# A change to a kernel

A Trainium2 kernel in raw Bass. Each change is traced through the code before it is run; then its result is given, and at the end why.

## The inputs

From the reference program:

~~~python
D_MODEL = 1024
BATCH = 1
SEQ = 256
DEPTH = 1
D_MIX = 2 * D_MODEL
ML_HEADS = 4
ML_DV = D_MODEL // ML_HEADS
ML_DQK = ML_DV // 2
ML_QK = ML_HEADS * ML_DQK
ML_WIDTH = ML_HEADS * ML_DV
SSM_WIDTH = D_MIX - ML_WIDTH
SSM_HEADDIM = 64
SSM_HEADS = SSM_WIDTH // SSM_HEADDIM
SSM_GROUPS = 4
SSM_STATE = 128
SSM_CONV_DIM = SSM_WIDTH + 2 * SSM_GROUPS * SSM_STATE
CONV_K = 5
CHUNK = 128
N_EXPERTS = 64
TOP_K = 8
N_EXPERT_GROUPS = 8
TOPK_GROUPS = 4
D_EXPERT = D_MODEL // 4
ROUTED_SCALE = 2.5
MOE_BLOCK = 512
LN_EPS = 1e-5
RMS_EPS = 1e-5
ALPHA = (2 * DEPTH) ** 0.25
BETA = (8 * DEPTH) ** -0.25
IN_SIZES = (ML_QK, ML_QK, ML_WIDTH, ML_WIDTH, 2 * ML_HEADS, 2 * ML_HEADS, SSM_WIDTH, SSM_CONV_DIM, 2 * SSM_HEADS)
IN_SCALES = (D_MODEL ** -0.5,) * 8 + (0.1 * D_MODEL ** -0.5,)
IN_SPLITS = tuple(int(s) for s in np.cumsum(IN_SIZES)[:-1])
D_IN_PROJ = sum(IN_SIZES)
kernel_name = 'hymba_mlstm_mamba2_moe_encoder_block'
~~~

The reference program's inputs, by name, type and shape:

~~~text
x: float32 [1, 256, 1024]
w_in: float32 [1, 1024, 6192]
ml_i_bias: float32 [1, 8]
ml_f_bias: float32 [1, 8]
ml_norm_w: float32 [1, 1024]
conv_w: float32 [1, 5, 2048]
conv_b: float32 [1, 2048]
dt_bias: float32 [1, 32]
a_log: float32 [1, 32]
d_skip: float32 [1, 16]
ssm_norm_w: float32 [1, 1024]
w_out: float32 [1, 2048, 1024]
ln1_g: float32 [1, 1024]
ln1_b: float32 [1, 1024]
w_router: float32 [1, 1024, 64]
router_bias: float32 [1, 64]
w_exp_gate: float32 [1, 64, 1024, 256]
w_exp_up: float32 [1, 64, 1024, 256]
w_exp_down: float32 [1, 64, 256, 1024]
w_sh_gate: float32 [1, 1024, 256]
w_sh_up: float32 [1, 1024, 256]
w_sh_down: float32 [1, 256, 1024]
ln2_g: float32 [1, 1024]
ln2_b: float32 [1, 1024]
~~~

## The kernel

This version passes the check below. Parts that the changes do not touch are left out, as marked.

~~~python
from contextlib import ExitStack
import concourse.bass as bass
from concourse import mybir
F32 = mybir.dt.float32
F32R = mybir.dt.float32r
BF16 = mybir.dt.bfloat16
I32 = mybir.dt.int32
ALU = mybir.AluOpType
ACT = mybir.ActivationFunctionType
AX_X = mybir.AxisListType.X
P = 128
D = 1024
S = 256
T = S // P
KD = D // P
H = 4
DV = D // H
# ... lines 18 to 25 left out
E = 64
# ... lines 27 to 29 left out
FE = D // 4
# ... lines 31 to 33 left out
R = P // 2
# ... lines 35 to 40 left out
KIB = 256
O_RING = 0
O_XT = 72 * KIB
O_XPAD = 80 * KIB
O_XBC = O_XPAD + CT * (S + 4)
O_V = O_XBC + CT * S
O_QK = O_V + T * H * (DV + 1)
O_ST = O_QK + 8 * KIB
# ... lines 49 to 62 left out
UNIT = 8 * KIB
CUNITS = 12
# ... lines 65 to 73 left out
STATIC_B = STATIC // 2
PER = 3
RJ = 8
LOOP0 = 5
EXTRA = 2
NARROW = 68
NJ = 144
PARTS = 3
PLACES = 20
PAIRED_FROM = 6
WHOLE_FROM = 10
SHARED_B = 10
SQUARES_AFTER = 1
SPLIT_K = 10
# ... lines 88 to 93 stand in the diff
    with ctx:
        def sem(name):
            return ctx.enter_context(nc.semaphore(name))
        def small(name, shape, dt=F32):
# ... lines 98 to 103 left out
        def at(off, *dims, rows=P):
# ... lines 105 to 107 left out
            v = arena[0:rows, off:off + n]
            if len(dims) == 2:
                v = v.rearrange("p (a b) -> p a b", a=dims[0])
            elif len(dims) == 3:
                v = v.rearrange("p (a b c) -> p a b c", a=dims[0], b=dims[1])
            return v
        bank = [ctx.enter_context(nc.psum_tensor(f"bank{i}", [P, 512], F32)) for i in range(8)]
        xT = at(O_XT, KD, S)
        unit = [at(O_RING + i * UNIT, UNIT) for i in range(RING_U)]
        PLACE_AT = [*[O_RING + i * UNIT for i in range(12)], *[O_W + i * UNIT for i in range(8)]]
        place = [at(o, UNIT) for o in PLACE_AT]
        assert len(place) == PLACES and UNIT == KD * 256 == 2 * D
# ... lines 120 to 122 left out
        xdt = at(O_XPAD, 2, T, D)
        ln1 = at(O_XPAD, 2, D)
# ... lines 125 to 127 left out
        osig = at(O_Z, T, D)
# ... lines 129 to 134 left out
        rows = [at(o, 2, 4, S) for o in (O_RING + 64 * KIB, O_XBC)]
# ... lines 136 to 171 left out
        y_hi = rounded("y_hi", O_ST, D)
        y_lo = rounded("y_lo", O_ST + D, D)
# ... lines 174 to 184 left out
        onehotT = [rounded(f"onehotT{i}", O_QK + 896 + 2 * T * NJ + i * 256, T, P) for i in range(2)]
        h_part = [nc.alloc_sbuf_tensor_at(f"h_part{i}", [P, T, D], BF16,
# ... lines 187 to 193 left out
        phhT = at(o_mo + 2 * P + 2 * FE, 2, P)
# ... lines 195 to 205 left out
        zb = small("zb", [P, P], BF16)
# ... lines 207 to 216 left out
        stat = small("stat", [P, 8, 6])
        mv = small("mv", [P, 8, 2])
        vv = small("vv", [P, 5, 16])
# ... lines 220 to 223 left out
        before = small("before", [P, P], BF16)
# ... lines 225 to 238 left out
        s_late = sem("s_late")
        s_ln2 = sem("s_ln2")
        s_xin = sem("s_xin")
        s_out = sem("s_out")
# ... lines 243 to 249 stand in the diff
        jobs_ready = sem("jobs_ready")
        prefix_ready = sem("prefix_ready")
        prefix_read = sem("prefix_read")
        perm_ready = sem("perm_ready")
# ... lines 254 to 309 left out
        slotT_read = sem("slotT_read")
        gu_ready = sem("gu_ready")
        silu_done = sem("silu_done")
        hidden_ready = sem("hidden_ready")
# ... lines 314 to 324 stand in the diff
        CPAIR, VSTEP, OSTEP, ZSTEP = 1, 13, 17, 21
        ZROWS = ((ZSTEP, ZSTEP + 1), (ZSTEP + 2,), (ZSTEP + 3,), ())
        ZUNIT = ZSTEP - CPAIR
        M_COL, M_COL2, M_ST, M_CB, M_XS, M_Y, M_SQ, M_H = 0, 1, 2, 6, 10, 14, 18, 20
        MIXED = ((SPLIT_K // 2 + 1, SPLIT_K // 2 + 1), (SPLIT_K // 2 + 2, SPLIT_K // 2 + 3))
        assert MIXED[1][1] == OUNITS
        SRC = {(d, t): [b for b, (bd, _, bt, _) in enumerate(BLOCKS) if (bd, bt) == (d, t)]
               for d in range(2) for t in range(T)}
        FIRST_LOADS = STATIC + RJ * LOOP0 + EXTRA
        FIRST_B = STATIC_B + PER * LOOP0 + EXTRA // 2 + T
        TURN_LOADS = 2 * RJ
        TURN_B = 2 * PER
        assert FIRST_B % 2 == 1
# ... lines 338 to 347 left out
        assert len(BATCHES) == FIRST_B and len(TURN) == TURN_B
        def shared(b, turn):
            return b - SHARED_B if turn is None and SHARED_B <= b < SHARED_B + T else None
        def routed(b, turn):
            if turn is not None:
                return turn * TURN_B + (FIRST_B - T + b)
            return b - min(max(b - SHARED_B, 0), T)
        def column(b, turn):
            if turn is None and b < FIRST_B:
                return BATCHES[b][1]
            if turn is None:
                return TURN[b - FIRST_B][1]
# ... lines 360 to 365 stand in the diff
            return TURN[(b if turn is not None else b - FIRST_B) % TURN_B][2]
        def loads_of(b, turn):
            w = width(b, turn)
            if shared(b, turn):
                return []
            if closes(b, turn) or (turn is None and b < PAIRED_FROM):
                return [[(part, q)] for part in range(PARTS) for q in range(w)]
            if turn is not None or b < WHOLE_FROM:
                return [[(0, q), (1, q)] for q in range(w)] + [[(2, q)] for q in range(w)]
            return [[(part, q) for part in range(PARTS)] for q in range(w)]
# ... lines 376 to 378 left out
        for turn, batches in ((None, FIRST_B), (0, TURN_B)):
            if turn is not None:
                before_turns = [fills[:], signals[:]]
            for b in range(batches):
                order[turn is None, b] = []
                for whole in loads_of(b, turn):
                    for i, third in enumerate(whole):
                        at_c = c % PLACES
                        if i == 0 or PLACE_AT[at_c] != PLACE_AT[at_c - 1] + UNIT:
                            first = at_c
                            signals[first] += 1
                            order[turn is None, b].append([])
                        order[turn is None, b][-1].append(third)
                        spot[(turn is None, b) + third] = (at_c, fills[at_c], first, signals[first])
                        fills[at_c] += 1
                        c += 1
        for part in range(PARTS):
            spot[True, SHARED_B + 1, part, 0] = spot[True, SHARED_B, part, 0]
        turn_fills, turn_signals = [[n - m for n, m in zip(x, y)] for x, y in zip((fills, signals), before_turns)]
        def home(b, turn, part, q):
            return spot[turn is None, b, part, q][0]
        def uses(b, turn, part, q):
            i, n, _, _ = spot[turn is None, b, part, q]
            return n if turn is None else turn * turn_fills[i] + n
        def signal(b, turn, part, q):
            return full[spot[turn is None, b, part, q][2]]
        def landed(b, turn, part, q):
            _, _, i, n = spot[turn is None, b, part, q]
            return n * 16 if turn is None else (turn * turn_signals[i] + n) * 16
        LN2_AT, RESULT = c % PLACES, (c + 1) % PLACES
        ln2 = place[LN2_AT].rearrange("p (i n) -> p i n", i=2)
        ytmp = place[RESULT].rearrange("p (t n) -> p t n", t=T)
# ... lines 411 to 413 left out
        def _(sp):
            for i in range(FIRST):
                k = slice(i * KD // FIRST, (i + 1) * KD // FIRST)
                sp.dma_start(wgi[:, k], a["wgi"][:, k]).then_inc(s_gatew[i], 16)
            sp.dma_start(unit[0][:, 0:UNIT // 2], a["wc"][0][:, 0:UNIT // 2]).then_inc(s_first, 16)
            sp.dma_start(unit[0][:, UNIT // 2:], a["wc"][0][:, UNIT // 2:]).then_inc(unit_full[0], 16)
            for u in range(1, UNITS):
                if u == 2:
                    sp.dma_start(ident[:], a["ident"]).then_inc(s_ident, 16)
                if u == CONV_AT:
                    sp.dma_start(at(O_CW, CT * TAPS), a["convw"]).then_inc(s_conv, 16)
                    sp.dma_start(convb[:], a["convb"]).then_inc(s_conv, 16)
                if u >= RING_U:
                    sp.wait_ge(proj_ready, u - RING_U + 2)
                if u < CUNITS:
                    src = a["wc"][u]
                elif u < ZUNIT:
                    src = a["wn"][u - CUNITS]
                elif u < CUNITS + RUNITS:
                    src = a["wc"][CUNITS + u - ZUNIT]
                else:
                    c = (u - CUNITS - RUNITS) * UNIT
                    src = a["wo"][:, c:c + UNIT]
                sp.dma_start(unit[u % RING_U], src).then_inc(unit_full[u % RING_U], 16)
            number = [sp.alloc_register(f"number{q}") for q in range(4)]
            def third(e, part):
                src = a["we"][e] if isinstance(e, int) else a["we"][bass.ds(e, 1)].rearrange("o p n -> (o p) n")
                return src[:, part * UNIT:(part + 1) * UNIT]
            def load_first(c):
                b, part, q = c // 6, c % 6 // 2, c % 2
                i = home(b, None, part, q)
                sp.dma_start(place[i], third(2 * b + q, part)).then_inc(signal(b, None, part, q), 16)
            def load_batch(b, turn):
                w = width(b, turn)
                jobs = []
                for q in range(0 if shared(b, turn) is not None else w):
                    c = column(b, turn) + q
                    sp.reg_load(number[q], eid[0:1, c:c + 1] if turn is None else eid[0:1, bass.ds(c, 1)])
# ... lines 452 to 458 stand in the diff
                            sp.wait_ge(free[home(b, turn, p, q)], uses(b, turn, p, q))
                    src = a["ws"]
                    if shared(b, turn) is None:
                        src = a["we"][bass.ds(jobs[q], 1)].rearrange("o p n -> (o p) n")
                    sp.dma_start(at(PLACE_AT[home(b, turn, part, q)], n * UNIT),
# ... lines 464 to 479 stand in the diff
            sp.wait_ge(ssm_ready, 3)
            load_first(14)
            sp.wait_ge(ssm_ready, 4)
            load_first(13)
            sp.wait_ge(decay_exp, FAMS * NB)
            load_first(15)
            sp.wait_ge(y_ready, 1)
            load_first(16)
            for u in range(4):
                sp.wait_ge(mix_used, u + 1)
                load_first(u)
            load_first(12)
            sp.wait_ge(y_ssm, G)
            load_first(17)
            sp.wait_ge(mix_used, 5)
            load_first(4)
            sp.wait_ge(mix_used, OUNITS)
            for u in range(5, RING_U):
                load_first(u)
            sp.wait_ge(h_ready, 2 * T)
            load_first(10)
            sp.wait_ge(logit_ready, T)
            load_first(9)
            sp.wait_ge(misc_ready, M_H + 4)
            sp.wait_ge(h_rest0, 2 * T)
            sp.wait_ge(h_part2, 3)
            load_first(11)
            sp.wait_ge(table_ready, 1)
            for b in range(STATIC_B, FIRST_B):
                load_batch(b, None)
            n_turns = sp.value_load(rounds[0:1, 0:1], min_val=1, max_val=6)
            with sp.Fori(0, n_turns) as j:
                for b in range(TURN_B):
                    load_batch(b, j)
# ... lines 514 to 522 stand in the diff
            nc.gpsimd.memset(xpad[:, :, 0:2], 0.0).then_inc(pads_ready, 1)
            nc.gpsimd.memset(xpad[:, :, S + 2:S + 4], 0.0).then_inc(pads_ready, 1)
            nc.gpsimd.memset(zb[:], 0.0).then_inc(pads_ready, 1)
            nc.gpsimd.memset(onesb[:], 1.0).then_inc(pads_ready, 1)
# ... lines 527 to 531 left out
            pool.dma_start(nrm, a["nrm"].to_broadcast([P, D])).then_inc(s_vec, 16)
# ... lines 533 to 537 left out
            def decay_rows(fam):
                i = ROWS_AT[fam]
                r0 = ML0 if fam == 0 else 4 * (fam - 1)
                pool.dma_start(rows[i], rows_hbm[:, :, r0:r0 + 4, :].to_broadcast([P, 2, 4, S])
                               ).then_inc(rows_full[i], 16)
                pool.wait_ge(rows_full[i], 16 * ROWS_AT[:fam + 1].count(i))
                for d, t in ((0, 0), (0, 1), (1, 0), (1, 1)):
                    c = rows[i][:, d, :, t * P:(t + 1) * P]
# ... lines 546 to 555 left out
            pool.dma_start(at(O_ST, T * D), a["x"]).then_inc(s_xin, 16)
# ... lines 557 to 560 left out
            pool.dma_start(at(O_XPAD, 2 * D), a["ln"][:, 0:2 * D].to_broadcast([P, 2 * D])).then_inc(s_late, 16)
# ... lines 562 to 569 left out
            def rest(t, c, count):
                pool.wait_ge(h_part0, count)
                nc.gpsimd.tensor_tensor(h_rest[:, t, c], h[:, t, c], h_part[0][:, t, c], ALU.subtract
                                        ).then_inc(h_rest0, 1)
            def third_part(t, c, count):
                pool.wait_ge(h_part1, count)
                nc.gpsimd.tensor_tensor(h_part[2][:, t, c], h_rest[:, t, c], h_part[1][:, t, c], ALU.subtract
                                        ).then_inc(h_part2, 1)
            halves = [slice(0, 512), slice(512, D)]
# ... lines 579 to 587 left out
            def pool_link(ins):
                ins.then_inc(s_pool, 1)
# ... lines 590 to 602 left out
        def _(pe):
# ... lines 604 to 642 left out
            for n in range(CPAIR + 4, CPAIR + 8):
                project_unit(n)
                if n == CPAIR + 4:
                    pe.wait_ge(s_ident, 16)
                    pe.wait_ge(em_ready, 1)
                    ps = misc(M_COL)
# ... lines 649 to 653 left out
                    ps = misc(M_COL2)
# ... lines 655 to 660 left out
            for hd in range(H):
                ps = misc(M_ST + hd)
# ... lines 663 to 671 left out
            for g in range(G):
                ps = misc(M_CB + g)
# ... lines 674 to 678 left out
            for m in range(4):
                ps = misc(M_XS + m)
# ... lines 681 to 706 left out
            for g in range(G):
# ... lines 708 to 718 left out
                for c in range(2):
                    ps = bank[6 + g % 2][:, c * S:(c + 1) * S]
                    for d, s, first, last in ((0, 0, True, False), (0, 1, False, False),
                                              (1, 0, False, False), (1, 1, False, True)):
                        for i in range(2):
# ... lines 724 to 732 left out
                            mm = nc.tensor.matmul(to, xdt[:, d, s, col:col + HP], mv_w, start=first, stop=last,
                                                  skip_group_check=True)
                mm.then_inc(ssm_ready, 1)
            def y_transpose(m):
                if m == 0:
                    pe.wait_ge(y_ready, 1)
                ps = misc(M_Y + m)
# ... lines 740 to 764 left out
            for k in range(SPLIT_K):
# ... lines 766 to 769 left out
                if k == SQUARES_AFTER:
                    pe.wait_ge(ones_ready, 1)
                    pe.wait_ge(sq_sum, G)
                    for m in range(2):
                        ps = misc(M_SQ + m)
# ... lines 775 to 782 left out
            def transposes(t):
                for half in range(2):
                    pe.wait_ge(h_ready, 2 * t + half + 1)
                    ps = misc(M_H + 2 * t + half)
# ... lines 787 to 841 left out
            def job_tables():
                pe.wait_ge(perm_ready, 1)
                pe.wait_ge(tokT_read, 1)
# ... lines 845 to 851 left out
            def gate_tables():
                pe.wait_ge(tokT_read, 2)
# ... lines 854 to 857 left out
            def gather(v, half):
                for k in range(4 * half, 4 * half + 4):
                    for t in range(T):
                        for i in range(3):
                            mm = nc.tensor.matmul(bank[1 + half][:, (k % 4) * P:(k % 4 + 1) * P],
                                                  h_part[i][:, t, k * P:(k + 1) * P], onehotb[v][:, t, :],
                                                  start=(t == 0 and i == 0), stop=(t == T - 1 and i == 2))
                mm.then_inc(gather_ready, 1)
            def gather_all(t, half):
                for k in range(4 * half, 4 * half + 4):
                    for i in range(3):
                        mm = nc.tensor.matmul(bank[1 + half][:, (k % 4) * P:(k % 4 + 1) * P],
# ... lines 870 to 881 stand in the diff
            gather(0, 0)
            prefixes()
            gather(0, 1)
            token_tables()
            def batch(b, turn, v):
                p = b if turn is None else turn * TURN_B + (FIRST_B + b)
                n = routed(b, turn)
# ... lines 889 to 894 stand in the diff
                rows = [slice(q * m, (q + 1) * m) for q in range(w)]
                def gather_next():
                    t_next = shared(b + 1, turn)
# ... lines 898 to 900 left out
                    if first:
# ... lines 902 to 904 left out
                    for half in range(2):
                        if half == 1 and not first:
                            pe.wait_ge(ylo_ready, n * 2 - 1)
# ... lines 908 to 910 left out
                            gather_all(t_next, half)
                if not first:
                    gather_next()
# ... lines 914 to 922 stand in the diff
                        job_tables()
                    for q in range(w):
                        mm = nc.tensor.matmul(bank[0][rows[q], :], hc[v][:, k, rows[q]],
                                              place[at_q[part][q]][:, c:c + 512],
                                              start=(k == 0), stop=(k == KD - 1))
                        if k % 4 == 3 and t_all != 0:
                            mm.then_inc(free[at_q[part][q]], 1)
                    if k == 4 and t_all is None:
                        if not first:
# ... lines 932 to 939 left out
                        cols = slice(c, c + w) if turn is None else bass.ds(c, w)
# ... lines 941 to 944 left out
                if t_all == 0:
                    mm.then_inc(sh_gu, 1)
                if scatters:
                    pe.wait_ge(ylo_ready, n * 2)
# ... lines 949 to 955 stand in the diff
                    gather_next()
                    gate_tables()
                    pe.wait_ge(gathered, 3)
                if t_all is None:
                    pe.wait_ge(slotT_read, n + 1)
                else:
                    pe.wait_ge(gathered, p * 2 + 3)
                pe.wait_ge(hidden_ready, p + 1)
                for f in range(2):
# ... lines 965 to 1012 stand in the diff
                k = slice(i * KD // FIRST, (i + 1) * KD // FIRST)
                act.dma_start(xT[:, k], a["xT"][:, k]).then_inc(s_gatew[i], 16)
            act.dma_start(rc[:], a["rc"]).then_inc(s_rc, 16)
# ... lines 1016 to 1019 left out
            def evac(n, dst, src, scale=1.0, func=ACT.Copy):
                act.wait_ge(proj_ready, n + 1)
                nc.scalar.activation(dst, src, func, scale=scale).then_inc(proj_evac, 1)
# ... lines 1023 to 1028 left out
            def decay_exps(fam, first=0, end=NB):
                for b, (d, s, t, diag) in list(enumerate(BLOCKS))[first:end]:
# ... lines 1031 to 1036 left out
                    for j in range(4):
                        ps = bank[2 + n % 2][:, j * P:(j + 1) * P]
                        hd = SH + j if fam == 0 else 4 * (fam - 1) + j
                        row = rows[ROWS_AT[fam]][:, d, j, t * P:(t + 1) * P]
                        if diag and d != t:
                            row = masked[ROWS_AT[fam]][:, d, j, :]
                        ex = nc.scalar.activation(ps, row, ACT.Exp,
# ... lines 1044 to 1073 left out
            nc.scalar.activation(vv[:, 1, 0:8], vv[:, 0, 0:8], ACT.Sqrt).then_inc(sqrt_done, 1)
# ... lines 1075 to 1102 left out
            def roots(c, count):
                act.wait_ge(var_ready, count)
                nc.scalar.activation(vv[:, 1, c], vv[:, 0, c], ACT.Sqrt)
                nc.scalar.activation(vv[:, 2, c], vv[:, 0, c], ACT.Copy, scale=-0.5).then_inc(sqrt_done, 1)
# ... lines 1107 to 1111 left out
            def first_part_of(t, c, count):
                act.wait_ge(h_ready, count)
                nc.scalar.activation(h_part[0][:, t, c], h[:, t, c], ACT.Copy).then_inc(h_part0, 1)
            def second_part_of(t, c, count):
                act.wait_ge(h_rest0, count)
                nc.scalar.activation(h_part[1][:, t, c], h_rest[:, t, c], ACT.Copy).then_inc(h_part1, 1)
# ... lines 1118 to 1131 left out
            def gather_copy(n, v, half):
                act.wait_ge(gather_ready, n)
                nc.scalar.activation(hc[v][:, 4 * half:4 * half + 4, :],
                                     bank[1 + half][:, :].rearrange("p (k c) -> p k c", k=4), ACT.Copy
# ... lines 1136 to 1139 left out
            nc.scalar.activation(rkT[0:E, :], bank[3][0:E, 0:S], ACT.Copy).then_inc(tokT_read, 1)
            nc.scalar.activation(gateT, bank[3][0:E, S:2 * S], ACT.Copy).then_inc(tokT_read, 1)
            def expert_batch(b, turn, v):
                p = b if turn is None else turn * TURN_B + (FIRST_B + b)
                q = width(b, turn) - 1
                n = routed(b, turn)
                first = turn is None and b == 0
                if not first:
# ... lines 1148 to 1151 left out
                else:
                    act.wait_ge(free[home(b, turn, 1, q)], uses(b, turn, 1, q) + 1)
                if not first:
                    act.wait_ge(hidden_ready, p)
                nc.scalar.activation(psg, bank[0][:, 0:FE], ACT.Silu).then_inc(silu_done, 1)
                if first:
                    gather_copy(3, 1, 0)
                    gather_copy(4, 1, 1)
                    act.wait_ge(rank_table, 2)
                    nc.scalar.activation(gateJ, bank[5][:, 0:T * NJ].rearrange("p (t q) -> p t q", t=T), ACT.Copy
                                         ).then_inc(gate_table, 1)
                if shared(b, turn) is not None:
# ... lines 1164 to 1171 stand in the diff
            with act.Fori(0, n_turns) as j:
                for b in range(TURN_B):
                    expert_batch(b, j, (FIRST_B + b) % 2)
            roots(slice(0, T), 4)
        @block.vector
        def _(dve):
            V = nc.vector
            chain = [0]
            def link(ins):
                ins.then_inc(s_dve, 1)
# ... lines 1182 to 1219 left out
            V.tensor_tensor(g_m, row_t, g_x, ALU.subtract).then_inc(em_arg, 1)
            dve.wait_ge(em_arg, 1)
            def misc_copy(m, dst, src):
                dve.wait_ge(misc_ready, m + 1)
                V.tensor_copy(dst, src).then_inc(misc_evac, 1)
# ... lines 1225 to 1228 left out
            def conv(c):
                link(V.tensor_scalar(xbc[:, c, :], xpad[:, c, 0:S], convw[:, c, 0:1], convb[:, c:c + 1],
                                     ALU.mult, ALU.add))
                for k in range(1, TAPS):
                    ins = V.scalar_tensor_tensor(out=xbc[:, c, :], in0=xpad[:, c, k:k + S],
# ... lines 1234 to 1237 left out
                ins.then_inc(conv_done, 1)
# ... lines 1239 to 1287 left out
            for t in range(T):
                for hd in range(H):
                    for d in range(2):
                        ps = ML_BANK[n % 4]
                        dst = hml[:, t, hd * DV:(hd + 1) * DV]
# ... lines 1293 to 1297 left out
                        if d == 0:
                            ins = V.tensor_scalar(dst, ps[:, 0:DV], dcol[:, 1:2], None, ALU.mult)
                        else:
                            ins = V.scalar_tensor_tensor(out=dst, in0=ps[:, 0:DV], scalar=dcol[:, 1:2], in1=dst,
                                                         op0=ALU.mult, op1=ALU.add)
                        ins.then_inc(ml_read, 1)
# ... lines 1304 to 1307 left out
            def rsqrt(c, count):
                dve.wait_ge(sqrt_done, count)
# ... lines 1310 to 1314 left out
            def ssm_out(g):
                dve.wait_ge(ssm_ready, g + 1)
                for c in range(2 * g, 2 * g + 2):
                    v = xbc[:, KD + c, :]
                    ins = V.scalar_tensor_tensor(out=v, in0=v, scalar=chan[:, c:c + 1],
                                                 in1=bank[6 + g % 2][:, c % 2 * S:(c % 2 + 1) * S],
                                                 op0=ALU.mult, op1=ALU.add)
                ins.then_inc(ssm_read, 1)
# ... lines 1323 to 1332 left out
            for i in range(8):
                ins = V.bn_stats(stat[:, i, :], hml[:, i // H, (i % H) * DV:(i % H + 1) * DV])
            link(ins)
            for i in range(8):
                ins = V.bn_aggr(mv[:, i, :], stat[:, i, :])
            link(ins)
            V.tensor_scalar(vv[:, 0, 0:8], mv[:, :, 1], EPS, None, ALU.add).then_inc(var_ready, 1)
# ... lines 1340 to 1348 left out
            V.tensor_tensor(hml[:, 1, 512:D], hml[:, 1, 512:D], ml_gate(3), ALU.mult).then_inc(y_ready, 1)
# ... lines 1350 to 1363 left out
            for m in range(2):
# ... lines 1365 to 1371 left out
                for g in range(2 * m, 2 * m + 2):
                    for c in range(2 * g, 2 * g + 2):
                        v = xbc[:, KD + c, :]
                        ins = V.scalar_tensor_tensor(out=v, in0=v, scalar=chan[:, KD + c:KD + c + 1],
                                                     in1=inv_s[m][:, g % 2 * S:(g % 2 + 1) * S],
                                                     op0=ALU.mult, op1=ALU.mult)
                    ins.then_inc(y_ssm, 1)
            def rsqrt_of(t, count):
                dve.wait_ge(sqrt_done, count)
# ... lines 1381 to 1384 left out
            def layer_norm():
                for t in range(T):
# ... lines 1387 to 1393 left out
                    V.tensor_scalar(vv[:, 0, t:t + 1], mv[:, t, 1:2], EPS, None, ALU.add).then_inc(var_ready, 1)
# ... lines 1395 to 1405 left out
            def top_k(t):
                dve.wait_ge(score_ready, t + 1)
                link(V.tensor_tensor(choice, score[:, t, :], rbias[:], ALU.add))
                for g in range(EG):
                    ins = V.max(top8[:, g, :], choice[:, g * 8:(g + 1) * 8])
# ... lines 1411 to 1432 left out
            V.tensor_tensor(h_part[2][:, 1, :], h_rest[:, 1, :], h_part[1][:, 1, :], ALU.subtract).then_inc(h_part2, 1)
            dve.wait_ge(rank_ready, 1)
            for t in range(T):
                ins = V.scalar_tensor_tensor(out=rk[:, t, :], in0=bank[3][:, 128 + t * E:128 + (t + 1) * E],
                                             scalar=1.0, in1=selb[:, t, :], op0=ALU.add, op1=ALU.mult)
            ins.then_inc(rk_ready, 1)
# ... lines 1439 to 1451 left out
            count, jobs, pre, turns = pc[:, 0:1], pc[:, 1:3], pc[:, 3:7], pc[:, 7:10]
# ... lines 1453 to 1460 left out
            V.tensor_copy(jobs_b[0:E, :], jobs).then_inc(jobs_ready, 1)
# ... lines 1462 to 1492 left out
            def expert_batch(b, turn, v):
                p = b if turn is None else turn * TURN_B + (FIRST_B + b)
# ... lines 1495 to 1497 left out
                is_routed = shared(b, turn) is None
                if is_routed:
# ... lines 1500 to 1503 left out
                    V.tensor_copy(onehotT[v][:], bank[1][:, 0:S].rearrange("p (t s) -> p t s", t=T)
                                  ).then_inc(slotT_read, 1)
                after = b + 2
                if shared(after, turn) is None:
# ... lines 1508 to 1510 left out
                    one_hot(p + 2, v, w2, table, slice(c, c + w2) if turn is None else bass.ds(c, w2))
                dve.wait_ge(silu_done, p + 1)
                if is_routed:
                    dve.wait_ge(slotT_read, n + 1)
                V.scalar_tensor_tensor(out=phh, in0=psg, scalar=gcol if is_routed else 1.0 / ALPHA, in1=bank[0][:, FE:2 * FE],
# ... lines 1516 to 1536 stand in the diff
            link(ins)
            V.tensor_scalar(vv[:, 0, 0:T], mv[:, 0:T, 1], EPS / ALPHA ** 2, None, ALU.add).then_inc(var_ready, 1)
            dve.wait_ge(var_ready, 4)
            def centre(t):
                for half in range(2):
                    c = slice(half * 512, (half + 1) * 512)
                    ins = V.scalar_tensor_tensor(out=ytmp[:, t, c], in0=bank[4 + 2 * t + half][:, :],
                                                 scalar=mv[:, t, 0:1], in1=ln2[:, 0, c], op0=ALU.subtract,
                                                 op1=ALU.mult)
                return ins
            dve.wait_ge(s_ln2, 16)
            link(centre(0))
            rsqrt(slice(0, T), 4)
# ... lines 1550 to 1557 stand in the diff
    import numpy as np
    f = np.float32
    v = {k: np.asarray(x) for k, x in v.items()}
    x = v["x"][0]
    w = v["w_in"][0]
    q0, k0, v0, o0, i0, f0, z0, c0, d0 = 0, 512, 1024, 2048, 3072, 3080, 3088, 4112, 6160
    rows = lambda m: m.reshape(-1, P, m.shape[1]).transpose(1, 0, 2)
    out = {}
    out["x"] = rows(x).reshape(P, T * D)
    out["xT"] = rows(x.T)
    wgi = np.zeros((D, 2, R), f)
    rc = np.zeros((R, RC), f)
    rc[:, 2] = NEG
    for d in range(2):
        m = slice(RD * d + ML0, RD * d + ML0 + H)
        s = slice(RD * d, RD * d + SH)
# ... lines 1574 to 1588 left out
    xbc_order = np.concatenate([np.arange(D, CH), np.arange(D)])
# ... lines 1590 to 1637 left out
~~~

## The check

Each version is built for the chip and then run in the instruction-level simulator with its race detector on. The run must end, and the outputs must be finite and agree with the reference within bounds. A version can fail by a data race, a semaphore race, a deadlock, NaN or inf, wrong values, a read of memory that it has not written, or a refusal by the build. The simulator fills memory that was never written with NaN and refuses most reads of bytes that still belong to an earlier tile.

## Change 1, to the kernel above

~~~diff
--- before.py
+++ after.py
@@ -88,6 +88,7 @@
 TABLES_K = 4
 ROUTE_PE = (4, 12, 5)
 LAST = 4
+IDLE_PE = 6
 NPK = 24
 def build(nc, a, out):
     ctx = ExitStack()
@@ -243,7 +244,9 @@
         s_pk = sem("s_pk")
         full = [sem(f"full{i}") for i in range(PLACES)]
         free = [sem(f"free{i}") for i in range(PLACES)]
-        last_down = [sem(f"last_down{q}") for q in range(LAST)]
+        last_up = sem("last_up")
+        last_down = sem("last_down")
+        last_piece = sem("last_piece")
         rk_ready = sem("rk_ready")
         tokT_ready = sem("tokT_ready")
         tokT_read = sem("tokT_read")
@@ -314,11 +317,16 @@
         hidT_ready = sem("hidT_ready")
         hidT_read = sem("hidT_read")
         down_ready = sem("down_ready")
+        down_piece = sem("down_piece")
+        yhi_piece = sem("yhi_piece")
+        ylo_piece = sem("ylo_piece")
+        moe_first = sem("moe_first")
         yhi_ready = sem("yhi_ready")
         ylo_ready = sem("ylo_ready")
         moe_ready = sem("moe_ready")
         out_ready = [sem(f"out_ready{t}") for t in range(T)]
         s_dve = sem("s_dve")
+        STORES = ((slice(0, D),), (slice(0, 512), slice(512, D)))
         ML_BANK = [bank[i] for i in (6, 7, 4, 5)]
         GU = slice(0, KD * 512)
         DOWN = slice(KD * 512, KD * 512 + 2 * D)
@@ -360,6 +368,8 @@
             return turn * RJ + (TURN[b % TURN_B][1] + b // TURN_B * RJ)
         def closes(b, turn):
             return turn is not None and b == TURN_B - 1
+        def flushes(b, turn):
+            return closes(b, turn) or (turn is None and b == FIRST_B - 1)
         def width(b, turn):
             if turn is None and b < FIRST_B:
                 return BATCHES[b][2]
@@ -452,7 +462,7 @@
                     jobs.append(sp.snap(number[q], min_val=0, max_val=E - 1))
                 for whole in order[turn is None, b]:
                     (part, q), n = whole[0], len(whole)
-                    if closes(b, turn) and part == PARTS - 1:
+                    if closes(b, turn) and part > 0:
                         break
                     for p, _ in whole:
                         if turn is not None or uses(b, turn, p, q):
@@ -464,16 +474,24 @@
                                  src[:, part * UNIT:(part + n) * UNIT]).then_inc(signal(b, turn, part, q), 16)
                 if not closes(b, turn):
                     return
-                for half in range(2):
-                    c = slice(half * D, (half + 1) * D)
+                for part in (1, 2):
+                    for half in range(2):
+                        c = slice(half * D, (half + 1) * D)
+                        for q in range(w):
+                            i = home(b, turn, part, q)
+                            dst, src = place[i][:, c], third(jobs[q], part)[:, c]
+                            if half == 0:
+                                sp.wait_ge(free[i], uses(b, turn, part, q))
+                                sp.dma_start(dst, src).then_inc(last_up if part == 1 else last_down, 16)
+                            elif part == 1:
+                                sp.dma_start(dst, src).then_inc(full[i], 16)
+                for piece in range(2):
+                    c = slice(piece * 256, (piece + 1) * 256)
                     for q in range(w):
-                        i = home(b, turn, PARTS - 1, q)
-                        dst, src = place[i][:, c], third(jobs[q], PARTS - 1)[:, c]
-                        if half == 0:
-                            sp.wait_ge(free[i], uses(b, turn, PARTS - 1, q))
-                            sp.dma_start(dst, src).then_inc(last_down[q], 16)
-                        else:
-                            sp.dma_start(dst, src).then_inc(full[i], 16)
+                        i = home(b, turn, 2, q)
+                        dst, src = [m[:, D:2 * D].rearrange("p (f n) -> p f n", f=2)[:, :, c]
+                                    for m in (place[i], third(jobs[q], 2))]
+                        sp.dma_start(dst, src).then_inc(last_piece if piece == 0 else full[i], 16)
             assert PARTS * STATIC == PLACES - 2
             sp.wait_ge(decay_exp, 4 * NB)
             load_first(8)
@@ -514,9 +532,10 @@
             sp.wait_ge(free[LN2_AT], n_turns * turn_fills[LN2_AT] + before_turns[0][LN2_AT])
             sp.dma_start(place[LN2_AT], a["ln"][:, 2 * D:4 * D].to_broadcast([P, 2 * D])).then_inc(s_ln2, 16)
             for t in range(T):
-                sp.wait_ge(out_ready[t], 1)
-                sp.dma_start(out[0, t * P:(t + 1) * P, :], ytmp[:, t, :]).then_inc(s_out, 16)
-            sp.wait_ge(s_out, 16 * T)
+                for i, c in enumerate(STORES[t]):
+                    sp.wait_ge(out_ready[t], i + 1)
+                    sp.dma_start(out[0, t * P:(t + 1) * P, c], ytmp[:, t, c]).then_inc(s_out, 16)
+            sp.wait_ge(s_out, 16 * sum(len(c) for c in STORES))
         @block.gpsimd
         def _(pool):
             nc.gpsimd.memset(vext[:, :, :, DV:DV + 1], 1.0).then_inc(pads_ready, 1)
@@ -870,12 +889,16 @@
                                               h_part[i][:, t, k * P:(k + 1) * P], identb[:],
                                               start=(i == 0), stop=(i == 2))
                 mm.then_inc(gather_ready, 1)
-            def scatter(t, v, first=False):
+            def scatter(t, v, halves=(0, 1), first=False):
                 for part in (y_hi, y_lo):
-                    for half in range(2):
-                        nc.tensor.matmul(bank[4 + 2 * t + half][:, :], onehotT[v][:, t, :],
-                                         part[:, half * 512:(half + 1) * 512],
-                                         start=(first and part is y_hi), stop=False, skip_group_check=True)
+                    for half in halves:
+                        mm = nc.tensor.matmul(bank[4 + 2 * t + half][:, :], onehotT[v][:, t, :],
+                                              part[:, half * 512:(half + 1) * 512],
+                                              start=(first and part is y_hi), stop=False, skip_group_check=True)
+                return mm
+            def idle_products(count):
+                for i in range(count):
+                    nc.tensor.matmul(bank[3][:, :], zb[:], h_part[0][:, 0, 0:512], start=True, stop=True)
             idle_front(ROUTE_PE[2])
             pe.wait_ge(h_part2, 3)
             pe.wait_ge(onehot_ready, 1)
@@ -889,6 +912,7 @@
                 first = turn is None and b == 0
                 t_all = shared(b, turn)
                 scatters = not first and shared(b - 1, turn) is None
+                left = (1,) if turn is not None and b == 0 else (0, 1)
                 w = width(b, turn)
                 m = P // w
                 at_q = [[home(b, turn, part, q) for q in range(w)] for part in range(PARTS)]
@@ -914,9 +938,14 @@
                     pe.wait_ge(hidden_ready, p)
                 for k in range(KD):
                     part, c = k // 4, k % 4 * 512
-                    if c == 0:
+                    if k == 4 and closes(b, turn):
+                        pe.wait_ge(last_up, (turn + 1) * (16 * LAST))
+                    elif c == 0 or (k == 6 and closes(b, turn)):
+                        if k == 6:
+                            idle_products(IDLE_PE)
                         for q in range(w):
                             pe.wait_ge(signal(b, turn, part, q), landed(b, turn, part, q))
+                    if c == 0:
                         if first:
                             pe.wait_ge(gathered, part + 1)
                     if first and k == TABLES_K:
@@ -949,7 +978,7 @@
                     if turn is None and b == 1:
                         pe.wait_ge(table_ready, 1)
                         pe.wait_ge(gate_table, 1)
-                    scatter(0, 1 - v, turn is None and b == 1)
+                    scatter(0, 1 - v, left, turn is None and b == 1)
                 elif not first:
                     residual(b - SHARED_B - 1)
                 if first:
@@ -965,48 +994,65 @@
                     mm = nc.tensor.transpose(bank[1][:, f * P:(f + 1) * P], phh[:, f * P:(f + 1) * P], ident[:])
                 mm.then_inc(hidT_ready, 1)
                 if scatters:
-                    scatter(1, 1 - v, turn is None and b == 1)
+                    scatter(1, 1 - v, left, turn is None and b == 1)
                 pe.wait_ge(hidT_read, p + 1)
                 pe.wait_ge(gathered, p * 2 + 4)
-                for q in range(w):
-                    if closes(b, turn):
-                        pe.wait_ge(last_down[q], (turn + 1) * 16)
-                    else:
+                if closes(b, turn):
+                    pe.wait_ge(last_down, (turn + 1) * (16 * LAST))
+                else:
+                    for q in range(w):
                         pe.wait_ge(signal(b, turn, 2, q), landed(b, turn, 2, q))
-                for half in range(2):
-                    if half == 1 and first:
-                        pe.wait_ge(tokT_read, 2)
-                    if half == 1 and closes(b, turn):
-                        for q in range(w):
-                            pe.wait_ge(signal(b, turn, 2, q), landed(b, turn, 2, q))
+                def down(ps, c, n, last=False):
                     for f in range(2):
                         for q in range(w):
+                            mm = nc.tensor.matmul(ps[rows[q], 0:n], phhT[:, f, rows[q]],
+                                                  place[at_q[2][q]][:, c + f * 512:c + f * 512 + n], start=(f == 0), stop=(f == 1))
+                            if last and f == 1:
+                                mm.then_inc(free[at_q[2][q]], 1)
+                    return mm
+                if t_all is not None:
+                    for half in range(2):
+                        for f in range(2):
                             c = half * D + f * 512
-                            if t_all is None:
-                                mm = nc.tensor.matmul(bank[2 + half][rows[q], :], phhT[:, f, rows[q]],
-                                                      place[at_q[2][q]][:, c:c + 512], start=(f == 0), stop=(f == 1))
-                            else:
-                                mm = nc.tensor.matmul(bank[4 + 2 * t_all + half][:, :], phhT[:, f, :],
-                                                      place[at_q[2][q]][:, c:c + 512], start=False, stop=False,
-                                                      skip_group_check=True)
-                            if half == 1 and f == 1 and t_all != 0:
-                                mm.then_inc(free[at_q[2][q]], 1)
-                    if half == 0 and t_all is None:
-                        mm.then_inc(down_ready, 1)
+                            mm = nc.tensor.matmul(bank[4 + 2 * t_all + half][:, :], phhT[:, f, :],
+                                                  place[at_q[2][0]][:, c:c + 512], start=False, stop=False,
+                                                  skip_group_check=True)
+                    if t_all != 0:
+                        mm.then_inc(free[at_q[2][0]], 1)
+                    return
+                down(bank[2], 0, 512).then_inc(down_ready, 1)
+                if first:
+                    pe.wait_ge(tokT_read, 2)
+                if not closes(b, turn):
+                    down(bank[3], D, 512, last=True)
+                if flushes(b, turn):
+                    pe.wait_ge(ylo_ready, n * 2 + 1)
+                    for t in range(T):
+                        scatter(t, v, (0,)).then_inc(moe_first, 1)
+                if closes(b, turn):
+                    pe.wait_ge(last_piece, (turn + 1) * (16 * LAST))
+                    down(bank[0], D, 256).then_inc(down_piece, 1)
+                    for q in range(w):
+                        pe.wait_ge(signal(b, turn, 2, q), landed(b, turn, 2, q))
+                    down(bank[3], D + 256, 256, last=True)
+                    pe.wait_ge(ylo_piece, turn + 1)
             for b in range(FIRST_B):
                 batch(b, None, b % 2)
             n_turns = pe.value_load(rounds[0:1, 0:1], min_val=1, max_val=6)
             with pe.Fori(0, n_turns) as j:
                 for b in range(TURN_B):
                     batch(b, j, (FIRST_B + b) % 2)
-            for half in range(2):
-                pe.wait_ge(ylo_ready, n_turns * (2 * TURN_B) + (2 * (FIRST_B - T) - 1 + half))
-                c = slice(half * 512, (half + 1) * 512)
+            for piece in range(2):
+                if piece:
+                    pe.wait_ge(ylo_ready, n_turns * (2 * TURN_B) + 2 * (FIRST_B - T))
+                c = slice(piece * 256, (piece + 1) * 256)
                 for t in range(T):
-                    nc.tensor.matmul(bank[4 + 2 * t + half][:, :], onehotT[0][:, t, :], y_hi[:, c],
+                    nc.tensor.matmul(bank[5 + 2 * t][:, c], onehotT[0][:, t, :], y_hi[:, 512:][:, c],
                                      start=False, stop=False, skip_group_check=True)
-                    nc.tensor.matmul(bank[4 + 2 * t + half][:, :], onehotT[0][:, t, :], y_lo[:, c],
-                                     start=False, stop=True, skip_group_check=True).then_inc(moe_ready, 1)
+                    mm = nc.tensor.matmul(bank[5 + 2 * t][:, c], onehotT[0][:, t, :], y_lo[:, 512:][:, c],
+                                          start=False, stop=True, skip_group_check=True)
+                    if piece:
+                        mm.then_inc(moe_ready, 1)
         @block.scalar
         def _(act):
             for i in range(FIRST):
@@ -1164,8 +1210,14 @@
                     return
                 act.wait_ge(down_ready, n + 1)
                 nc.scalar.activation(y_hi[:, 0:512], bank[2][:, :], ACT.Copy).then_inc(yhi_ready, 1)
+                if closes(b, turn):
+                    act.wait_ge(down_piece, turn + 1)
+                    nc.scalar.activation(y_hi[:, 512:768], bank[0][:, 0:256], ACT.Copy).then_inc(yhi_piece, 1)
                 act.wait_ge(free[home(b, turn, 2, q)], uses(b, turn, 2, q) + 1)
-                nc.scalar.activation(y_hi[:, 512:D], bank[3][:, :], ACT.Copy).then_inc(yhi_ready, 1)
+                if closes(b, turn):
+                    nc.scalar.activation(y_hi[:, 768:D], bank[3][:, 0:256], ACT.Copy).then_inc(yhi_ready, 1)
+                else:
+                    nc.scalar.activation(y_hi[:, 512:D], bank[3][:, :], ACT.Copy).then_inc(yhi_ready, 1)
             for b in range(FIRST_B):
                 expert_batch(b, None, b % 2)
             n_turns = act.value_load(rounds[0:1, 0:1], min_val=1, max_val=6)
@@ -1516,21 +1568,32 @@
                                        op0=ALU.mult, op1=ALU.mult).then_inc(hidden_ready, 1)
                 dve.wait_ge(hidT_ready, p + 1)
                 V.tensor_copy(phhT, bank[1][:, 0:2 * P].rearrange("p (f s) -> p f s", f=2)).then_inc(hidT_read, 1)
-                for half in range(2 if is_routed else 0):
-                    dve.wait_ge(yhi_ready, n * 2 + (half + 1))
-                    c = slice(half * 512, (half + 1) * 512)
-                    V.tensor_tensor(y_lo[:, c], bank[2 + half][:, :], y_hi[:, c].bitcast(F32),
-                                    ALU.subtract).then_inc(ylo_ready, 1)
+                if not is_routed:
+                    return
+                def rest_of_y(c, ps):
+                    return V.tensor_tensor(y_lo[:, c], ps, y_hi[:, c].bitcast(F32), ALU.subtract)
+                dve.wait_ge(yhi_ready, n * 2 + 1)
+                rest_of_y(slice(0, 512), bank[2][:, :]).then_inc(ylo_ready, 1)
+                if closes(b, turn):
+                    for t in range(T):
+                        dve.wait_ge(moe_first, turn * T + (T + t + 1))
+                        V.bn_stats(stat[:, 2 * t, :], bank[4 + 2 * t][:, :])
+                    dve.wait_ge(yhi_piece, turn + 1)
+                    rest_of_y(slice(512, 768), bank[0][:, 0:256]).then_inc(ylo_piece, 1)
+                dve.wait_ge(yhi_ready, n * 2 + 2)
+                if closes(b, turn):
+                    rest_of_y(slice(768, D), bank[3][:, 0:256]).then_inc(ylo_ready, 1)
+                else:
+                    rest_of_y(slice(512, D), bank[3][:, :]).then_inc(ylo_ready, 1)
             for b in range(FIRST_B):
                 expert_batch(b, None, b % 2)
             n_turns = dve.value_load(rounds[0:1, 0:1], min_val=1, max_val=6)
             with dve.Fori(0, n_turns) as j:
                 for b in range(TURN_B):
                     expert_batch(b, j, (FIRST_B + b) % 2)
-            for half in range(2):
-                for t in range(T):
-                    dve.wait_ge(moe_ready, 2 * half + t + 1)
-                    ins = V.bn_stats(stat[:, 2 * t + half, :], bank[4 + 2 * t + half][:, :])
+            for t in range(T):
+                dve.wait_ge(moe_ready, t + 1)
+                ins = V.bn_stats(stat[:, 2 * t + 1, :], bank[5 + 2 * t][:, :])
             link(ins)
             for t in range(T):
                 ins = V.bn_aggr(mv[:, t, :], stat[:, 2 * t:2 * t + 2, :].rearrange("p a b -> p (a b)"))
@@ -1550,8 +1613,9 @@
             for t in range(T):
                 if t == 1:
                     link(centre(1))
-                V.scalar_tensor_tensor(out=ytmp[:, t, :], in0=ytmp[:, t, :], scalar=vv[:, 3, t:t + 1],
-                                       in1=ln2[:, 1, :], op0=ALU.mult, op1=ALU.add).then_inc(out_ready[t], 1)
+                for c in STORES[t]:
+                    V.scalar_tensor_tensor(out=ytmp[:, t, c], in0=ytmp[:, t, c], scalar=vv[:, 3, t:t + 1],
+                                           in1=ln2[:, 1, c], op0=ALU.mult, op1=ALU.add).then_inc(out_ready[t], 1)
 NAMES = ["wgi", "xT", "wc", "wn", "wo", "ws", "we", "before", "rc", "ident", "negm", "convw", "convb", "chan", "rbias",
          "nrm", "ln", "x", "wr", "pk"]
 def layout(**v):
~~~

### Trace

1. Hunks in order.
- `IDLE_PE = 6`.
- Semaphores: four `last_down` become `last_up`, `last_down`, `last_piece`. New are `down_piece`, `yhi_piece`, `ylo_piece`, `moe_first`. `STORES` is added, and `flushes`.
- SP: the closing batch of a turn loads part 1 in halves, and part 2 as one half and two 256-column pieces, in `place[i]`.
- SP output: `ytmp[:, 1]` is stored in two halves.
- PE: `scatter` takes halves. `idle_products` writes bank[3]. The k loop waits at 4 and 6. `left` is added. `down` is a helper; the closing batch uses bank[2], bank[0] and bank[3]. Half 0 is scattered early, with a final tail of two pieces in banks 5 and 7.
- ACT: y_hi second half in two pieces when closing.
- DVE: y_lo in pieces, bn_stats of banks 4 and 6 inside the loop, stores in pieces.

2. Do the closing loads cover every byte? UNIT = 2048. `order` lists closing thirds singly, so `break` at `part > 0` leaves only part 0 in the first loop. Part 1 is then 0:1024 (`last_up`) and 1024:2048 (`full[i]`). Part 2 is 0:1024 (`last_down`), then columns D + f*512 + piece*256 for f = 0, 1. `down(..., D, 256)` reads D + f*512 to +256, and `down(..., D + 256, 256)` reads the rest. Each byte is loaded and read once.

3. Can a shared semaphore be met by wrong increments? With LAST = 4, turn 0 adds 4*16 = 64 to `last_up`, and PE waits for 64, so all four must finish. Turn 1's DMAs follow `sp.wait_ge(free[i], uses(...))`, and that place's release comes after PE passed the turn 0 wait. The same chain holds `last_down` and `last_piece`, because `free` of part 2 is incremented only in `last=True`, after both waits. The DMA page warns that DMAs in flight on one semaphore can fill each other's count, and this wait takes the full sum. `full[i]` still gets one 16 per use.

4. K loop, closing batch: k=0 waits for part 0. k=4 waits for `last_up` and reads columns 0:512; k=5 reads 512:1024. k=6 runs `idle_products(6)`, then waits for `signal(b, turn, 1, q)`, and k=6, 7 read 1024:2048. The data waits are right.

5. Is bank[3] free when `idle_products` writes it? The line is `nc.tensor.matmul(bank[3][:, :], zb[:], ..., start=True, stop=True)`. It overwrites the whole bank. The previous batch (b = 4 of the turn, routed) left its second down half in bank[3]: `down(bank[3], D, 512, last=True)`. Its readers are ACT (`y_hi[:, 512:D]`) and DVE, `rest_of_y(slice(512, D), bank[3][:, :]).then_inc(ylo_ready, 1)`.
With n the routed number of the closing batch, that DVE read raises `ylo_ready` to n*2. PE waits for n*2 only at `if scatters: pe.wait_ge(ylo_ready, n * 2)`, which stands after the k loop. The product at k=6 precedes it.

6. Does another wait cover the DVE read? `gather_next` before the loop waits for `ylo_ready, n * 2 - 1`, which is the first half from bank[2]. `pe.wait_ge(hidden_ready, p)` is the previous batch's hidden, which DVE finishes before phhT and both y_lo halves. `last_up` and `full` come from DMAs gated by PE's own `free`. At k=4 some lines (932 to 939, 941 to 944) are left out; they feed bank[1], whose previous content ACT copies, so a `gathered` wait would fit. That would order ACT's bank[3] read, since ACT is in order, but ACT waits on nothing from DVE's last y_lo. `slotT_read, n + 1` would imply the read, but PE waits for it after the loop. One line left out could still hold such a wait; no printed one does.

7. What follows from it? DVE waits for `yhi_ready, n*2` in its own numbering, and then reads bank[3], while PE may already be at k=6. Timing is generous: 24 gather products and 24 of 512 columns lie between. So the values probably stay right, but nothing orders the accesses. The PSUM page says a TensorE write and a VectorE read in one bank and quadrant collide.

8. Bank[0] reuse for `down(bank[0], D, 256)`: PE waited for `hidden_ready, p + 1`; DVE had waited for `silu_done`, so both readers of bank[0] are done. The next turn's k=0 rewrites it after `pe.wait_ge(ylo_piece, turn + 1)`, and DVE's read there follows `yhi_piece`. Ordered on both sides.

9. Early scatter. FIRST_B = 3 + 15 + 1 + 2 = 21. Batch 20 has v = 0; n = 18, and PE waits for `ylo_ready` 37, which DVE gives with its first half. The next batch has v = 1, `left = (1,)`, and scatters 1 - v = 0, half 1 only. Closing batch b=5: v = 26 % 2 = 0, matching `onehotT[0]` at the end. No half is added twice or dropped.

10. `moe_first`: batch 20 gives 2; turn 0 gives 3 and 4, and DVE waits for `turn*T + (T + t + 1)` = 3, 4. For turn 2: 7, 8. The next write of bank 4 is in batch 1 of the next turn, after `ylo_ready` n*2 from a later DVE instruction. PE does not wait on the stats while DVE waits on it, so no cycle. The last turn's stats see the finished banks 4 and 6.

11. WAR on y_hi 512:768: ACT writes after `down_piece`, which PE raises after scattering the previous batch. y_lo likewise through `yhi_piece`. The tail's piece 0 reads these after `ylo_piece`; piece 1 waits for 12*n_turns + 38, the exact total. `moe_ready` reaches 2, the waits are 1 and 2.

12. Shared batches: only q = 0 has a `spot` for SHARED_B + 1, so w is 1 and `at_q[2][0]` is equivalent. The stores wait for 1 and 2 on `out_ready[1]` and 48 on `s_out`, with three stores. Operands in the pieces are fp32 PSUM reads with one PSUM input each, so they are legal.

13. Weighing: loads, counts, bank[0] and the early scatter close. The idle products into bank[3] ahead of `ylo_ready, n * 2` stay open, on the first turn already. The forecast is a race on bank[3] between the PE write and the DVE subtraction of the preceding batch, unless a line left out at k=4 orders it.

Verdict before the run: it fails with a data race (chance of passing: 33 in 100).

### Result

The version failed with a data race.

~~~text
PsumBankConflict: PSUM bank conflict (core 0): PE WRITE(bank3) and the earlier DVE READ(bank3) both use PSUM bank 3, partitions 0-31, and nothing orders them: the earlier instruction is DVE instruction #602 and engine PE is only synchronized with DVE instructions through #601.
Prior Instruction I-7401 : DVE TensorTensor wait:S[yhi_ready]>=R[DVE_tmp_7398] out=[dt.float32r@y_lo_55_set+512:[[1024, 128], [1, 512]]] in=[dt.float32@bank3_set:[[512, 128], [1, 512]], dt.float32@y_hi_54_set+512:[[1024, 128], [1, 512]]] op=AluOpType.subtract  update:S[ylo_ready]++1
Current Instruction I-5370 :  PE Matmult out=[dt.float32@bank3_set:[[512, 128], [1, 512]]] in=[dt.bfloat16@h_part0_58_set:[[2048, 128], [1, 512]], dt.bfloat16@zb_set:[[128, 128], [1, 128]]] start_tensor_calc=True stop_tensor_calc=True tile_size=(128, 128) tile_position=(0, 0) 
~~~

## Trying a fix

Step 5 found this. PE I-5370, with zb and h_part0, is the idle product; DVE #602, I-7401, is the preceding batch's subtraction from bank3; PE knows only #601. Waiting for its `ylo_ready` count before the products supplies the order, and no other bank is plainly free.

~~~diff
--- before.py
+++ after.py
@@ -943,4 +943,5 @@
                     elif c == 0 or (k == 6 and closes(b, turn)):
                         if k == 6:
+                            pe.wait_ge(ylo_ready, n * 2)
                             idle_products(IDLE_PE)
                         for q in range(w):
~~~

The count `n * 2` includes DVE's last read of bank[3], and that read follows ACT's copy through `yhi_ready`, so both readers are done. The same wait already stands after the loop, so the count is reachable; k = 6 and 7 release nothing that the printed lines of the preceding DVE batch need, so a deadlock is unlikely. A second race that this one hid, or a left-out line, is the remaining risk. Chance of passing: 85 in 100.

The patched version passed the check.

The run confirms that the printed race on bank[3] is closed and that the added wait brings no deadlock in the simulator; the patched version was not run on a chip. It is a cure: PE now waits for the count that DVE raises with its last read of the bank. It gives up the overlap of the closing batch's idle products, and of its products at k = 6 and 7, with that subtraction. The idle products themselves stay, and the printed lines show no second place to mend.

## Why change 1 failed

The PSUM page gives the rule: accesses by two engines to one bank and quadrant must be ordered, whatever the data. Before the change, the closing batch's next printed write to bank[3] was its own down product, and the `ylo_ready` wait after the k loop stood ahead of it.

A chip is exposed too. Overlap raises `PSUM_COLLISION`, and a late DVE read would take zeros and give a wrong `y_lo`. How often the timing meets this was not run.

The trace in hindsight. The forecast was right, by the right cause. Step 5 decided it, and step 6 closed the other printed waits.

Step 10's "PE does not wait on the stats while DVE waits on it" holds only for the time in which DVE waits for `moe_first`. PE does wait on the stats later, through `ylo_piece`, which DVE raises after both `bn_stats`. There is no cycle, because PE raises `moe_first` before that wait.

Step 7 misplaces a count. In DVE's own numbering the wait before the bank[3] read is `yhi_ready, n * 2 + 2`. It equals n * 2 only with n counted for the closing batch, and the finding does not depend on it.

Step 6 rested partly on left-out lines about `gathered`. The first result settles that none of them ordered DVE's read. "values probably stay right" in step 7 is a guess that no run tested. The patched version's pass bears out the trace on bank[0], the early scatter and the shared load semaphores, for the simulator only.

To carry over. When filler matmuls are added to keep TensorE busy, treat their PSUM target as a real write. Check that every other engine's last access to that bank, in the quadrants that the filler writes, is waited for before the filler's place in the queue, not merely before the next useful write.
